# Moving half of the low-part weight splits in the merge chunks from the Vector engine to a negated copy plus an accumulating DMA

A Trainium2 kernel in raw Bass, reviewed for correctness before it was run.

## The reference

~~~python
import math
import jax, jax.numpy as jnp
from jax import lax
import numpy as np
D_MODEL = 2048
BATCH = 1
SEQ = 256
DEPTH = 1
DIFF_V_DIM = 128
DIFF_QK_DIM = 64
DIFF_WIDTH = D_MODEL // 2
DIFF_HEADS = DIFF_WIDTH // DIFF_V_DIM
FOX_HEAD_DIM = 128
FOX_WIDTH = D_MODEL // 2
FOX_HEADS = FOX_WIDTH // FOX_HEAD_DIM
ROPE_THETA = 500000.0
ROPE_DIM = DIFF_QK_DIM // 4
BLOCK_Q = 128
EPS = 1e-6
SPLIT_SIZES = (
    DIFF_HEADS * 2 * DIFF_QK_DIM,
    DIFF_HEADS * 2 * DIFF_QK_DIM,
    DIFF_WIDTH,
    DIFF_WIDTH,
    FOX_WIDTH,
    FOX_WIDTH,
    FOX_WIDTH,
    FOX_WIDTH,
    FOX_HEADS,
    D_MODEL,
    D_MODEL,
)
N_IN = sum(SPLIT_SIZES)
kernel_name = "hybrid_diffattn_fox_gated_block"
def rmsnorm(x, g):
    xf = x.astype(jnp.float32)
    y = xf * lax.rsqrt(jnp.mean(xf * xf, axis=-1, keepdims=True) + EPS)
    return (y * g.astype(jnp.float32)).astype(x.dtype)
def partial_rope(x, pos):
    half = ROPE_DIM // 2
    inv = ROPE_THETA ** (-jnp.arange(half, dtype=jnp.float32) * 2.0 / ROPE_DIM)
    ang = pos.astype(jnp.float32)[:, None] * inv[None, :]
    shape = (1, pos.shape[0]) + (1,) * (x.ndim - 3) + (half,)
    cos = jnp.cos(ang).reshape(shape).astype(x.dtype)
    sin = jnp.sin(ang).reshape(shape).astype(x.dtype)
    x1 = x[..., :half]
    x2 = x[..., half:ROPE_DIM]
    return jnp.concatenate([x1 * cos - x2 * sin, x2 * cos + x1 * sin, x[..., ROPE_DIM:]], axis=-1)
def causal_mask(q0, kend):
    qpos = jnp.arange(q0, q0 + BLOCK_Q)
    kpos = jnp.arange(kend)
    return qpos[:, None] >= kpos[None, :]
def diff_attention(q, k, v, lam):
    S = q.shape[1]
    scale = DIFF_QK_DIM ** -0.5
    outs = []
    for i in range(S // BLOCK_Q):
        q0, q1 = i * BLOCK_Q, (i + 1) * BLOCK_Q
        s = jnp.einsum('bqhmd,bkhmd->bhmqk', q[:, q0:q1], k[:, :q1]).astype(jnp.float32) * scale
        s = jnp.where(causal_mask(q0, q1), s, -jnp.inf)
        p = jax.nn.softmax(s, axis=-1)
        a = p[:, :, 0] - lam * p[:, :, 1]
        outs.append(jnp.einsum('bhqk,bkhd->bqhd', a.astype(v.dtype), v[:, :q1]))
    return jnp.concatenate(outs, axis=1)
def forgetting_attention(q, k, v, log_f):
    S = q.shape[1]
    scale = FOX_HEAD_DIM ** -0.5
    c = jnp.cumsum(log_f, axis=1).transpose(0, 2, 1)
    outs = []
    for i in range(S // BLOCK_Q):
        q0, q1 = i * BLOCK_Q, (i + 1) * BLOCK_Q
        s = jnp.einsum('bqhd,bkhd->bhqk', q[:, q0:q1], k[:, :q1]).astype(jnp.float32) * scale
        s = s + (c[:, :, q0:q1, None] - c[:, :, None, :q1])
        s = jnp.where(causal_mask(q0, q1), s, -jnp.inf)
        p = jax.nn.softmax(s, axis=-1)
        outs.append(jnp.einsum('bhqk,bkhd->bqhd', p.astype(v.dtype), v[:, :q1]))
    return jnp.concatenate(outs, axis=1)
def hybrid_mixer(h, w_in, lq1, lk1, lq2, lk2, g_subln, b_f, w_proj_a, w_proj_b, w_out, layer_idx):
    B, S, _ = h.shape
    pos = jnp.arange(S)
    z = jnp.einsum('bsd,dn->bsn', h, w_in)
    idx = np.cumsum(np.array(SPLIT_SIZES))[:-1].tolist()
    qa, ka, va, ga, qb, kb, vb, gb, fl, ma, mb = jnp.split(z, idx, axis=-1)
    qa = partial_rope(qa.reshape(B, S, DIFF_HEADS, 2, DIFF_QK_DIM), pos)
    ka = partial_rope(ka.reshape(B, S, DIFF_HEADS, 2, DIFF_QK_DIM), pos)
    va = va.reshape(B, S, DIFF_HEADS, DIFF_V_DIM)
    lam_init = 0.8 - 0.6 * math.exp(-0.3 * layer_idx)
    lam = (jnp.exp(jnp.sum(lq1.astype(jnp.float32) * lk1.astype(jnp.float32)))
           - jnp.exp(jnp.sum(lq2.astype(jnp.float32) * lk2.astype(jnp.float32))) + lam_init)
    oa = diff_attention(qa, ka, va, lam)
    oa = rmsnorm(oa, g_subln) * (1.0 - lam_init)
    oa = oa.reshape(B, S, DIFF_WIDTH) * jax.nn.silu(ga)
    ya = jnp.einsum('bsw,wd->bsd', oa, w_proj_a)
    log_f = jax.nn.log_sigmoid((fl + b_f).astype(jnp.float32))
    ob = forgetting_attention(qb.reshape(B, S, FOX_HEADS, FOX_HEAD_DIM),
                              kb.reshape(B, S, FOX_HEADS, FOX_HEAD_DIM),
                              vb.reshape(B, S, FOX_HEADS, FOX_HEAD_DIM), log_f)
    ob = ob.reshape(B, S, FOX_WIDTH) * jax.nn.silu(gb)
    yb = jnp.einsum('bsw,wd->bsd', ob, w_proj_b)
    m = jax.nn.sigmoid(ma) * ya + jax.nn.sigmoid(mb) * yb
    return jnp.einsum('bsd,de->bse', m, w_out)
def setup_inputs(seed: int = 0) -> dict:
    key = jax.random.key(seed)
    ks = jax.random.split(key, 14)
    f32 = jnp.float32
    x = jax.random.normal(ks[0], (BATCH, SEQ, D_MODEL), f32)
    g_norm = 1.0 + 0.02 * jax.random.normal(ks[1], (DEPTH, D_MODEL), f32)
    w_in = jax.random.normal(ks[2], (DEPTH, D_MODEL, N_IN), f32) * D_MODEL ** -0.5
    lambda_q1 = 0.1 * jax.random.normal(ks[3], (DEPTH, DIFF_QK_DIM), f32)
    lambda_k1 = 0.1 * jax.random.normal(ks[4], (DEPTH, DIFF_QK_DIM), f32)
    lambda_q2 = 0.1 * jax.random.normal(ks[5], (DEPTH, DIFF_QK_DIM), f32)
    lambda_k2 = 0.1 * jax.random.normal(ks[6], (DEPTH, DIFF_QK_DIM), f32)
    g_subln = 1.0 + 0.02 * jax.random.normal(ks[7], (DEPTH, DIFF_V_DIM), f32)
    b_forget = jax.random.uniform(ks[8], (DEPTH, FOX_HEADS), f32, minval=1.0, maxval=4.0)
    w_proj_a = jax.random.normal(ks[9], (DEPTH, DIFF_WIDTH, D_MODEL), f32) * DIFF_WIDTH ** -0.5
    w_proj_b = jax.random.normal(ks[10], (DEPTH, FOX_WIDTH, D_MODEL), f32) * FOX_WIDTH ** -0.5
    w_out = jax.random.normal(ks[11], (DEPTH, D_MODEL, D_MODEL), f32) * D_MODEL ** -0.5
    g_final = 1.0 + 0.02 * jax.random.normal(ks[12], (D_MODEL,), f32)
    return {"x": x, "g_norm": g_norm, "w_in": w_in,
            "lambda_q1": lambda_q1, "lambda_k1": lambda_k1,
            "lambda_q2": lambda_q2, "lambda_k2": lambda_k2,
            "g_subln": g_subln, "b_forget": b_forget,
            "w_proj_a": w_proj_a, "w_proj_b": w_proj_b, "w_out": w_out,
            "g_final": g_final}
def reference(x, g_norm, w_in, lambda_q1, lambda_k1, lambda_q2, lambda_k2, g_subln,
              b_forget, w_proj_a, w_proj_b, w_out, g_final):
    for l in range(DEPTH):
        h = rmsnorm(x, g_norm[l])
        x = x + hybrid_mixer(h, w_in[l], lambda_q1[l], lambda_k1[l], lambda_q2[l], lambda_k2[l],
                             g_subln[l], b_forget[l], w_proj_a[l], w_proj_b[l], w_out[l], l)
    return rmsnorm(x, g_final)
_drawn_inputs = setup_inputs
def setup_inputs(seed=0):
    import zlib
    import numpy as np
    out = dict(_drawn_inputs(seed))
    spreads = {}
    factors = {'g_norm': 4.816,
     'lambda_q1': 8.0,
     'lambda_k1': 5.904,
     'lambda_q2': 8.0,
     'lambda_k2': 2.718,
     'g_subln': 8.0,
     'g_final': 2.903}
    for name, (base, spread) in spreads.items():
        noise = np.random.default_rng([zlib.crc32(name.encode()), seed]).standard_normal(out[name].shape)
        drawn = base * np.exp(spread * noise) if base else spread * noise
        out[name] = __import__('jax').numpy.asarray(drawn.astype(out[name].dtype))
    for name, factor in factors.items():
        out[name] = (out[name] * factor).astype(out[name].dtype)
    return out
~~~

## The kernel before

This version passed the check below.

Parts that the change does not touch are left out, as marked.

~~~python
import math
import numpy as np
import concourse.bass as bass
from concourse import mybir
from contextlib import ExitStack
P = 128
D_MODEL = 2048
SEQ = 256
M_TILES = SEQ // P
KT = D_MODEL // P
HEADS = 8
HD = 128
QK = 64
WIDTH = 1024
ROPE_HALF = 8
EPS = 1e-6
NEG = -3.0e38
LAM_INIT = 0.8 - 0.6 * math.exp(-0.3 * 0)
CHUNK = 512
RING = 4
TILES = 8
Z_SLOTS = 3
FL_COLS = 2 * HD + HEADS
SLOT = 1088
FL_COL = 8 * WIDTH
MERGE_COL = FL_COL + HEADS
N_HEADS = 2 * HEADS
MERGE, PROJ, OUT = N_HEADS, N_HEADS + 8, N_HEADS + 12
C_ZERO, C_MASK, C_TRI, C_IDENT, C_ONE = 0, P, 2 * P, 3 * P, 4 * P
C_COS, C_SIN, C_BF, C_GS, C_LAM = 5 * P, 5 * P + 16, 5 * P + 32, 5 * P + 40, 5 * P + 41
C_ALL = C_LAM + 4 * QK
def fill_of(c):
    return c if c < 2 else c + 1
def build(nc, x, xT, g_cols, consts_in, w_main, w_fl, g_final, out):
    fp32 = mybir.dt.float32
    fp32r = mybir.dt.float32r
    ALU = mybir.AluOpType
    ACT = mybir.ActivationFunctionType
    AX = mybir.AxisListType
    x_v = x[0].rearrange("(m p) n -> p m n", p=P)
    out_v = out[0].rearrange("(m p) n -> p m n", p=P)
    c_rows_dram = nc.dram_tensor("c_rows_dram", [HEADS, SEQ], fp32, kind="Internal").ap()
    ctx = ExitStack()
    with ctx:
        def sb(name, shape, dt=fp32):
            return ctx.enter_context(nc.sbuf_tensor(name, shape, dt))
        def bank(name):
            return ctx.enter_context(nc.psum_tensor(name, [P, 512], fp32))
        def sem(name):
            return ctx.enter_context(nc.semaphore(name))
# ... lines 51 to 107 left out
        b_row = consts[:, C_BF:C_BF + HEADS]
        g_sub = consts[:, C_GS:C_GS + 1]
        lam_in = consts[:, C_LAM:C_LAM + 4 * QK].rearrange("p (i d) -> p i d", i=4)
        xT_sb = x_sb[:].rearrange("p (k n) -> p k n", k=KT)
        x_res = x_sb[:].rearrange("p (m n) -> p m n", m=M_TILES)
        x_sq = gates[:, 0, :].rearrange("p (k n) -> p k n", k=KT)
        m_a = z_sb[:, 0]
        m_b = z_sb[:, 1]
        y_sb = gates[:, 0, :].rearrange("p (m n) -> p m n", m=M_TILES)
        yg = gates[:, 1, :].rearrange("p (m n) -> p m n", m=M_TILES)
        square_out = z_sb[:, 2]
        last_hi = oT_hi[:].rearrange("p (t a) n -> p t (a n)", t=4).rearrange("p t (k n) -> p t k n", k=2)
        last_lo = oT_lo[:].rearrange("p (t a) n -> p t (a n)", t=4).rearrange("p t (k n) -> p t k n", k=2)
        Z = [bank(f"Z{i}") for i in range(4)]
        A, B, C, Dk = bank("A"), bank("B"), bank("C"), bank("Dk")
        LAST = ((0, slice(3 * CHUNK, 4 * CHUNK), Z[0]),
                (1, slice(3 * CHUNK, 7 * CHUNK // 2), Z[1]), (1, slice(7 * CHUNK // 2, 4 * CHUNK), A))
        ACT_OUT, DVE_OUT, LAST_OUT = slice(0, 3 * CHUNK // 2), slice(3 * CHUNK // 2, 3 * CHUNK), slice(3 * CHUNK, 4 * CHUNK)
        raw_loaded = [sem(f"raw_loaded{i}") for i in range(RING)]
        first_half = sem("first_half")
        hi_ready, lo_ready, w_used = sem("hi_ready"), sem("lo_ready"), sem("w_used")
        evac = [sem("evac0"), sem("evac1")]
        x_loaded = [sem(f"x_loaded{i}") for i in range(TILES)]
        g_loaded, consts_loaded = sem("g_loaded"), sem("consts_loaded")
        warm_ready = sem("warm_ready")
        xh_ready, xl_ready, x_squared, x_summed = sem("xh_ready"), sem("xl_ready"), sem("x_squared"), sem("x_summed")
        ms_done, ms_ready, rstd_ready = sem("ms_done"), sem("ms_ready"), sem("rstd_ready")
        half_ready, pool_const = sem("half_ready"), sem("pool_const")
        fl_ready, softplus_ready, log_f_ready = sem("fl_ready"), sem("softplus_ready"), sem("log_f_ready")
        c_done, c_nat_ready, cT_done, c_neg_ready = sem("c_done"), sem("c_nat_ready"), sem("cT_done"), sem("c_neg_ready")
        c_stored, rows_loaded = sem("c_stored"), sem("rows_loaded")
        lam_dots, lam_exps, lam_ready = sem("lam_dots"), sem("lam_exps"), sem("lam_ready")
        act_step, dve_step, pool_step = sem("act_step"), sem("dve_step"), sem("pool_step")
        scale_ready, tanh_ready = sem("scale_ready"), sem("tanh_ready")
        rope_ready, bias_ready = sem("rope_ready"), sem("bias_ready")
        qkT_done, qkT_hi_ready, qkT_ready = sem("qkT_done"), sem("qkT_hi_ready"), sem("qkT_ready")
        scores_done, max_ready, exp_done, probs_ready = sem("scores_done"), sem("max_ready"), sem("exp_done"), sem("probs_ready")
        pT_done, pT_ready, o_done = sem("pT_done"), sem("pT_ready"), sem("o_done")
        o_squared, o_ms_ready, o_rstd_ready, og_ready = sem("o_squared"), sem("o_ms_ready"), sem("o_rstd_ready"), sem("og_ready")
        oT_done, oT_hi_ready, oT_lo_ready = sem("oT_done"), sem("oT_hi_ready"), sem("oT_lo_ready")
        merge_ready, m_ready, mT_done = sem("merge_ready"), sem("m_ready"), sem("mT_done")
        mT_hi_ready, mT_lo_ready = sem("mT_hi_ready"), sem("mT_lo_ready")
        xres_loaded, gf_loaded = sem("xres_loaded"), sem("gf_loaded")
        y_squared, yg_ready = sem("y_squared"), sem("yg_ready")
        y_ms_ready, y_rstd_ready = sem("y_ms_ready"), sem("y_rstd_ready")
        out_ready, out_stored = [sem("out_ready0"), sem("out_ready1")], sem("out_stored")
        def width(t):
            return 4 * FL_COLS if 8 <= t < 12 else 2 * CHUNK
        def raw_count(t):
            return 16 * (t // RING + 1)
        def k_view(buf, t, k, n):
            return buf[:, t % RING, 0:k * n].rearrange("p (k n) -> p k n", k=k)
        block = ctx.enter_context(nc.Block())
        @block.sync
        def _(sp):
            def load(t):
                if t >= RING:
                    sp.wait_ge(lo_ready, t - RING + 1)
                src = w_fl[t - 8] if 8 <= t < 12 else w_main[t if t < 8 else t - 4]
                sp.dma_start(w_raw[:, t % RING, 0:width(t)], src).then_inc(raw_loaded[t % RING], 16)
            for t in range(TILES):
                if t >= 4:
                    sp.dma_start(xT_sb[:, 2 * t:2 * t + 2, :], xT[:, 2 * t:2 * t + 2, :]).then_inc(x_loaded[t], 16)
                if t == 0:
                    sp.dma_start(w_raw[:, 0, 0:CHUNK], w_main[0][:, 0:CHUNK]).then_inc(first_half, 16)
                    sp.dma_start(w_raw[:, 0, CHUNK:2 * CHUNK], w_main[0][:, CHUNK:2 * CHUNK]).then_inc(raw_loaded[0], 16)
                else:
                    load(t)
            for t in range(TILES, 8 * OUT):
                load(t)
            sp.wait_ge(oT_done, N_HEADS)
            sp.dma_start(x_res, x_v).then_inc(xres_loaded, 16)
            sp.dma_start(rows[:], g_final.rearrange("(a n) -> a n", a=1).to_broadcast([P, D_MODEL])).then_inc(gf_loaded, 16)
            for t in range(8 * OUT, 8 * OUT + 32):
                load(t)
            for m in range(M_TILES):
                for i, cols in enumerate((DVE_OUT, LAST_OUT)):
                    sp.wait_ge(out_ready[1], 2 * m + i + 1)
                    sp.dma_start(out_v[:, m, cols], yg[:, m, cols]).then_inc(out_stored, 16)
            sp.wait_ge(out_stored, 3 * M_TILES * 16)
        @block.tensor
        def _(pe):
            def split_product(acc, a_hi, a_lo, b_hi, b_lo, first, last):
                pe.matmul(acc, a_hi, b_hi, start=first, stop=False)
                pe.matmul(acc, a_hi, b_lo, start=False, stop=False)
                return pe.matmul(acc, a_lo, b_hi, start=False, stop=last)
            def tile(t, pair, stat_hi, stat_lo, k0, ks, n, first, last):
                pe.wait_ge(hi_ready, t + 1)
                pe.wait_ge(lo_ready, t + 1)
                hi, lo = k_view(w_hi, t, ks, n), k_view(w_lo, t, ks, n)
                for kk in range(ks):
                    for m in range(M_TILES):
                        tok = slice(m * P, (m + 1) * P)
                        mm = split_product(Z[2 * pair + m][:, 0:n], stat_hi[:, k0 + kk, tok], stat_lo[:, k0 + kk, tok],
                                           hi[:, kk], lo[:, kk], first and kk == 0, last and kk == ks - 1)
                mm.then_inc(w_used, 1)
            def banks_free(fill):
                pe.wait_ge(evac[0], fill - 1)
                pe.wait_ge(evac[1], fill - 1)
            def z_tile(c, j):
                tile(8 * c + j, fill_of(c) % 2, hT_hi, hT_lo, 2 * j, 2, CHUNK, j == 0, j == TILES - 1)
            def head_transposes(h):
                if h < HEADS:
                    pe.wait_ge(evac[0], fill_of(h) + 1)
                    pe.wait_ge(evac[1], fill_of(h) + 1)
                else:
                    pe.wait_ge(rope_ready, h - HEADS + 1)
                if h >= 2:
                    pe.wait_ge(og_ready, h - 1)
                for i in range(2):
# ... lines 218 to 221 left out
            def scores(h):
                pe.wait_ge(qkT_ready, h + 1)
                if h >= 2:
                    pe.wait_ge(oT_lo_ready, h - 1)
                parts = [slice(0, P)] if h < HEADS else [slice(0, QK), slice(QK, 2 * QK)]
                for S, part in zip((B, C), parts):
                    pe.matmul(S[:, 0:P], qk0T[part, 0, :], qk0T[part, 1, :], start=True, stop=True)
# ... lines 229 to 232 left out
            def prob_transposes(h):
                if h < HEADS:
                    pe.wait_ge(exp_done, h + 1)
                else:
                    pe.wait_ge(probs_ready, h - HEADS + 1)
                for b in range(3):
# ... lines 239 to 278 left out
            for j in range(TILES):
                hi, lo = k_view(w_hi, j, 2, CHUNK), k_view(w_lo, j, 2, CHUNK)
                for part, (x_part, w_part) in enumerate(((hT_hi, hi), (hT_lo, hi), (hT_hi, lo))):
                    for kk in range(2):
                        if part == 0:
# ... lines 284 to 286 left out
                            else:
                                pe.wait_ge(hi_ready, j + 1)
                        if part == 1:
                            pe.wait_ge(xl_ready, 2 * j + kk + 1)
                        if part == 2 and kk == 0:
                            pe.wait_ge(lo_ready, j + 1)
                        for m in range(M_TILES):
                            mm = pe.matmul(Z[m][:], x_part[:, 2 * j + kk, m * P:(m + 1) * P], w_part[:, kk],
# ... lines 295 to 307 left out
            for j in range(4):
                tile(12 + j, 0, hT_hi, hT_lo, 4 * j, 4, 2 * HD, j == 0, j == 3)
            for c in range(2, PROJ):
                banks_free(fill_of(c))
                for j in range(TILES):
                    z_tile(c, j)
                    if c == 2 and j == 0:
                        pe.wait_ge(log_f_ready, 1)
                        pe.matmul(B[:, 0:HEADS], tri, log_f[:, 0, :], start=True, stop=True)
                        pe.matmul(B[:, HEADS:2 * HEADS], ones, log_f[:, 0, :], start=True, stop=False)
                        pe.matmul(B[:, HEADS:2 * HEADS], tri, log_f[:, 1, :], start=False, stop=True).then_inc(c_done, 1)
                    if c == 2 and j == 1:
                        pe.wait_ge(c_nat_ready, 1)
                        for m in range(M_TILES):
                            mm = pe.matmul(C[0:HEADS, m * P:(m + 1) * P], c_nat[:, m, :], ident, start=True, stop=True)
                        mm.then_inc(cT_done, 1)
                    if c == 2 and j == 5:
                        pe.wait_ge(c_neg_ready, 1)
                    attention(c, j)
            for n in range(4):
                for j in range(TILES):
                    branch = j // 4
                    if j % 4 == 0:
                        banks_free(25 + 2 * n + branch)
                    if n == 0 and j < 4:
                        pe.wait_ge(oT_lo_ready, HEADS + 2 * j + 2)
                    tile(8 * (PROJ + n) + j, 1 - branch, oT_hi, oT_lo, (HEADS if j < 4 else 0) + 2 * (j % 4), 2, CHUNK,
                         j % 4 == 0, j % 4 == 3)
                    if j == 1 and n > 0:
                        merged_transposes(n - 1)
            for n in range(3):
                banks_free(33 + n)
                for j in range(TILES):
                    if n == 0:
                        pe.wait_ge(mT_lo_ready, j + 1)
                    tile(8 * (OUT + n) + j, (33 + n) % 2, hT_hi, hT_lo, 2 * j, 2, CHUNK, j == 0, j == TILES - 1)
                    if n == 0 and j == 1:
                        merged_transposes(3)
            banks_free(36)
            for part, (m, y_cols, acc) in enumerate(LAST):
                tok = slice(m * P, (m + 1) * P)
                n = y_cols.stop - y_cols.start
                cols = slice(y_cols.start - 3 * CHUNK, y_cols.stop - 3 * CHUNK)
                for j in range(TILES):
                    t = 8 * (OUT + 3) + j
                    if part == 0:
                        pe.wait_ge(hi_ready, t + 1)
                        pe.wait_ge(lo_ready, t + 1)
                    hi, lo = (last_hi[:, j], last_lo[:, j]) if j < 4 else (k_view(w_hi, t, 2, CHUNK), k_view(w_lo, t, 2, CHUNK))
                    for kk in range(2):
                        k = 2 * j + kk
                        mm = split_product(acc[:, 0:n], hT_hi[:, k, tok], hT_lo[:, k, tok], hi[:, kk, cols],
                                           lo[:, kk, cols], k == 0, k == KT - 1)
                mm.then_inc(w_used, 1)
        @block.scalar
        def _(act):
            def split(t):
                if t >= RING:
                    act.wait_ge(w_used, t - RING + 1)
                act.wait_ge(raw_loaded[t % RING], raw_count(t))
                n = width(t)
                act.activation(w_hi[:, t % RING, 0:n], w_raw[:, t % RING, 0:n], ACT.Copy).then_inc(hi_ready, 1)
            def evacuate(c):
                act.wait_ge(w_used, 8 * c + 8)
                act.activation(z_sb[:, c % Z_SLOTS, 0], Z[2 * (fill_of(c) % 2)][:], ACT.Copy,
                               scale=rstd[:, 0:1]).then_inc(evac[0], 1)
            def x_part(j):
                act.wait_ge(x_loaded[j], 16)
                for kk in range(2):
                    k = 2 * j + kk
                    act.activation(hT_hi[:, k, :], xT_sb[:, k, :], ACT.Copy, scale=g_col[:, k:k + 1]).then_inc(xh_ready, 1)
            def x_square(j):
                act.activation(x_sq[:, 2 * j:2 * j + 2, :], xT_sb[:, 2 * j:2 * j + 2, :], ACT.Square,
                               scale=D_MODEL ** -0.5).then_inc(x_squared, 1)
            act.dma_start(xT_sb[:, 0:2, :], xT[:, 0:2, :]).then_inc(x_loaded[0], 16)
            act.dma_start(g_col[:], g_cols).then_inc(g_loaded, 16)
            for j in range(1, 4):
                act.dma_start(xT_sb[:, 2 * j:2 * j + 2, :], xT[:, 2 * j:2 * j + 2, :]).then_inc(x_loaded[j], 16)
            act.wait_ge(warm_ready, 1)
            act.activation(table_probe[:], warm[:, 0:1], ACT.Copy)
            act.wait_ge(g_loaded, 16)
            x_part(0)
            act.wait_ge(hi_ready, 1)
            for j in range(1, TILES):
                x_part(j)
# ... lines 393 to 403 left out
            act.wait_ge(fl_ready, 1)
            act.activation(z_sb[:, 1, 0, 0:2 * HD], Z[2][:, 0:2 * HD], ACT.Copy, scale=rstd[:, 0:1]).then_inc(evac[0], 1)
            split(13)
            act.activation(fl_abs[:], fl[:], ACT.Abs).then_inc(act_step, 1)
            act.wait_ge(act_step, 1)
            act.activation(fl_abs[:], fl_abs[:], ACT.Exp, scale=-1.0).then_inc(act_step, 1)
            act.wait_ge(act_step, 2)
            act.activation(fl_abs[:], fl_abs[:], ACT.Ln, bias=1.0).then_inc(softplus_ready, 1)
# ... lines 412 to 417 left out
            act.wait_ge(w_used, 16)
            act.activation(z_sb[:, 1, 0, 2 * HD:4 * HD], Z[0][:, 0:2 * HD], ACT.Copy, scale=rstd[:, 0:1]).then_inc(evac[0], 1)
            def head_qkT(h):
                act.wait_ge(qkT_done, h + 1)
                act.activation(qk0T[:], A[:].rearrange("p (i n) -> p i n", i=2)[:, :, 0:P], ACT.Copy)
                act.activation(qkT_hi[:], A[:, P:4 * P], ACT.Copy).then_inc(qkT_hi_ready, 1)
            def head_pT(h):
                act.wait_ge(pT_done, h + 1)
                act.activation(pT[:], Dk[:, 0:3 * P], ACT.Copy).then_inc(pT_ready, 1)
            def tanh(h):
                act.wait_ge(evac[1], fill_of(h) + 1)
                act.wait_ge(evac[0], fill_of(h) + 1)
                act.activation(gate_tanh[:], z_sb[:, h % Z_SLOTS, :, 3 * HD:4 * HD], ACT.Tanh, scale=0.5).then_inc(tanh_ready, 1)
            def exps(h):
                act.wait_ge(max_ready, h + 1)
# ... lines 433 to 446 left out
            def gated_hi(h):
                branch = h // HEADS
                act.wait_ge(oT_done, h + 1)
                act.wait_ge(scale_ready, 1)
                act.activation(oT_hi[:, h, :], C[:, 0:SEQ], ACT.Copy, scale=o_scale[:, branch:branch + 1]).then_inc(oT_hi_ready, 1)
            def merge_tanh(c):
                act.wait_ge(w_used, 8 * c + 8)
                cols = slice((c - MERGE) * CHUNK, (c - MERGE + 1) * CHUNK)
                for m in range(M_TILES):
                    act.activation(gates[:, m, cols], Z[2 * (fill_of(c) % 2) + m][:], ACT.Tanh,
                                   scale=half_rstd[:, m:m + 1]).then_inc(evac[m], 1)
            act.wait_ge(half_ready, 1)
            for c in range(2, PROJ):
# ... lines 460 to 476 left out
                else:
                    if c == MERGE:
                        act.wait_ge(evac[1], fill_of(MERGE))
                    merge_tanh(c)
            def merged_hi(n):
                act.wait_ge(mT_done, n + 1)
                for b in range(2):
                    act.activation(hT_hi[:, 4 * n + 2 * b:4 * n + 2 * b + 2, :], (A, B)[b][:].rearrange("p (a n) -> p a n", a=2),
                                   ACT.Copy, scale=0.5).then_inc(mT_hi_ready, 1)
            def square(m, piece, cols, residuals):
                act.wait_ge(evac[m], residuals)
                act.activation(square_out[:, m, 0:cols.stop - cols.start], y_sb[:, m, cols], ACT.Square, scale=D_MODEL ** -0.5,
                               accum_out=y_ssq[:, m, piece:piece + 1]).then_inc(y_squared, 1)
            for n in range(4):
                for j in range(TILES):
                    if j == 2 and n > 0:
                        merged_hi(n - 1)
                    split(8 * (PROJ + n) + j + RING)
            for n in range(3):
                for j in range(TILES):
                    if n == 0 and j == 2:
                        merged_hi(3)
                    t = 8 * (OUT + n) + j + RING
                    if n == 2 and j >= 4:
                        act.wait_ge(raw_loaded[t % RING], raw_count(t))
                        act.activation(last_hi[:, j - 4], k_view(w_raw, t, 2, CHUNK), ACT.Copy).then_inc(hi_ready, 1)
                    else:
                        split(t)
                for m in range(M_TILES):
                    square(m, n, slice(n * CHUNK, (n + 1) * CHUNK), 34 + n)
            for j in range(4, TILES):
                t = 8 * (OUT + 3) + j
                act.wait_ge(w_used, t - TILES + 1)
                act.wait_ge(raw_loaded[t % RING], raw_count(t))
                act.activation(k_view(w_hi, t, 2, CHUNK), k_view(w_raw, t, 2, CHUNK), ACT.Copy).then_inc(hi_ready, 1)
            for part, (m, cols, _) in enumerate(LAST):
                piece = 4 if part == 2 else 3
                square(m, piece, cols, 34 + piece)
                if part == 1:
                    continue
                act.wait_ge(yg_ready, 6)
                act.wait_ge(y_rstd_ready, m + 1)
                act.activation(yg[:, m, ACT_OUT], yg[:, m, ACT_OUT], ACT.Copy, scale=rstd[:, m:m + 1]).then_inc(out_ready[0], 1)
                act.wait_ge(out_ready[0], m + 1)
                act.dma_start(out_v[:, m, ACT_OUT], yg[:, m, ACT_OUT]).then_inc(out_stored, 16)
        @block.vector
        def _(dve):
            step = [0]
            def chained(ins):
                step[0] += 1
                ins.then_inc(dve_step, 1)
                dve.wait_ge(dve_step, step[0])
            def counted(ins):
                step[0] += 1
                ins.then_inc(dve_step, 1)
                return step[0]
            def split(t):
                dve.wait_ge(hi_ready, t + 1)
                n = width(t)
                dve.tensor_tensor(w_lo[:, t % RING, 0:n], w_raw[:, t % RING, 0:n], w_hi[:, t % RING, 0:n].bitcast(fp32),
                                  ALU.subtract).then_inc(lo_ready, 1)
            def evacuate(c):
                dve.wait_ge(w_used, 8 * c + 8)
                dve.tensor_scalar(z_sb[:, c % Z_SLOTS, 1], Z[2 * (fill_of(c) % 2) + 1][:], rstd[:, 1:2], None,
                                  ALU.mult).then_inc(evac[1], 1)
            def x_part(j):
                for kk in range(2):
                    k = 2 * j + kk
                    dve.wait_ge(xh_ready, k + 1)
                    dve.scalar_tensor_tensor(hT_lo[:, k, :], xT_sb[:, k, :], g_col[:, k:k + 1], hT_hi[:, k, :].bitcast(fp32),
                                             ALU.mult, ALU.subtract).then_inc(xl_ready, 1)
            def x_sum(j):
                dve.wait_ge(x_squared, j + 1)
                if j > 1:
                    dve.wait_ge(x_summed, j - 1)
                before = x_sq[:, 0:2, :] if j == 1 else x_ssq[:]
                dve.tensor_tensor(x_ssq[:], before, x_sq[:, 2 * j:2 * j + 2, :], ALU.add).then_inc(x_summed, 1)
            dve.memset(warm[:], 0.0).then_inc(warm_ready, 1)
            dve.memset(o_scale[:, 0:1], 0.5)
            dve.wait_ge(g_loaded, 16)
            for j in range(TILES):
                if j == 0:
                    dve.wait_ge(first_half, 16)
                    dve.tensor_copy(w_hi[:, 0, 0:CHUNK], w_raw[:, 0, 0:CHUNK]).then_inc(first_half, 1)
                    dve.wait_ge(raw_loaded[0], 16)
                    dve.tensor_copy(w_hi[:, 0, CHUNK:2 * CHUNK], w_raw[:, 0, CHUNK:2 * CHUNK]).then_inc(hi_ready, 1)
                x_part(j)
                split(j)
# ... lines 565 to 570 left out
            dve.wait_ge(ms_done, 1)
            dve.tensor_scalar(ms[:], A[:, 0:M_TILES], EPS, None, ALU.add).then_inc(ms_ready, 1)
            dve.wait_ge(rstd_ready, 1)
            dve.tensor_scalar(half_rstd[:], rstd[:], 0.5, None, ALU.mult).then_inc(half_ready, 1)
# ... lines 575 to 583 left out
            for i in range(2):
                dve.tensor_tensor_reduce(lam_tmp[:, i], lam_in[:, 2 * i, :], lam_in[:, 2 * i + 1, :], 1.0, 0.0,
                                         ALU.mult, ALU.add, lam_dot[:, i:i + 1]).then_inc(lam_dots, 1)
            split(14)
            dve.wait_ge(softplus_ready, 1)
# ... lines 589 to 598 left out
            def masked_max(h):
# ... lines 600 to 602 left out
                for i in range(1 if h < HEADS else 2):
                    add0, add1 = (bias[:, 0:P], bias[:, P:3 * P]) if h < HEADS else (mask, zero_mask)
                    S = (B, C)[i]
# ... lines 606 to 654 left out
            for c in range(2, PROJ):
                for j in range(TILES):
# ... lines 657 to 671 left out
                    if j == 5:
# ... lines 673 to 676 left out
                        if HEADS <= c - 3 < N_HEADS:
                            dve.wait_ge(o_squared, c - 3 - HEADS + 1)
                            dve.tensor_scalar(o_ms[:], o_ssq[:], 1.0 / HD, EPS, ALU.mult, ALU.add).then_inc(o_ms_ready, 1)
                    if j == 6:
                        if HEADS <= c - 3 < N_HEADS:
# ... lines 682 to 695 left out
            def gate_branch(n, branch, dst):
                dve.wait_ge(w_used, 8 * (PROJ + n) + 4 + 4 * branch)
                cols = slice(n * CHUNK + branch * D_MODEL, (n + 1) * CHUNK + branch * D_MODEL)
                for m in range(M_TILES):
                    dve.scalar_tensor_tensor(dst[:, m, :], gates[:, m, cols], 1.0, Z[2 * (1 - branch) + m][:],
                                             ALU.add, ALU.mult).then_inc(evac[m], 1)
            dve.wait_ge(evac[0], 25)
            dve.wait_ge(evac[1], 25)
            for n in range(4):
# ... lines 705 to 711 left out
                dve.wait_ge(evac[1], 2 * n + 27)
                dve.tensor_tensor(m_a, m_a, m_b, ALU.add).then_inc(m_ready, 1)
            dve.wait_ge(xres_loaded, 16)
            def residual(m, n):
                sl = slice(n * CHUNK, (n + 1) * CHUNK)
                dve.tensor_tensor(y_sb[:, m, sl], Z[2 * ((33 + n) % 2) + m][:], x_res[:, m, sl], ALU.add).then_inc(evac[m], 1)
            for n in range(3):
                for j in range(TILES):
# ... lines 720 to 722 left out
                    if n == 2 and j >= 4:
                        dve.wait_ge(hi_ready, t + 1)
                        dve.tensor_tensor(last_lo[:, j - 4], k_view(w_raw, t, 2, CHUNK), last_hi[:, j - 4].bitcast(fp32),
                                          ALU.subtract).then_inc(lo_ready, 1)
                    else:
                        split(t)
# ... lines 729 to 734 left out
            dve.wait_ge(y_squared, 6)
            dve.tensor_reduce(ms[:], y_ssq[:, :, 0:3], AX.X, ALU.add).then_inc(y_ms_ready, 1)
            dve.wait_ge(y_ms_ready, 1)
            dve.tensor_scalar(y_part[:], ms[:], EPS, None, ALU.add).then_inc(y_ms_ready, 1)
            for part, (m, cols, acc) in enumerate(LAST):
                dve.wait_ge(w_used, 8 * (OUT + 3) + part + 1)
                dve.tensor_tensor(y_sb[:, m, cols], acc[:, 0:cols.stop - cols.start], x_res[:, m, cols],
                                  ALU.add).then_inc(evac[m], 1)
                dve.wait_ge(y_squared, 7 + part)
                dve.wait_ge(y_ms_ready, 2 + part)
                if part == 1:
                    dve.tensor_tensor(y_part[:, 1:2], y_ssq[:, 1, 3:4], y_part[:, 1:2], ALU.add).then_inc(y_ms_ready, 1)
                    continue
                dve.tensor_tensor(ms[:, m:m + 1], y_ssq[:, m, 3 + m:4 + m], y_part[:, m:m + 1], ALU.add).then_inc(y_ms_ready, 1)
                dve.wait_ge(y_rstd_ready, m + 1)
                dve.wait_ge(yg_ready, 6)
# ... lines 751 to 755 left out
        def _(pool):
            step = [0]
            def chained(ins):
                step[0] += 1
                ins.then_inc(pool_step, 1)
                pool.wait_ge(pool_step, step[0])
            pool.memset(neg_half[:], -0.5).then_inc(pool_const, 1)
            pool.wait_ge(hi_ready, 5)
            pool.dma_start(consts[:], consts_in).then_inc(consts_loaded, 16)
            pool.wait_ge(pool_const, 1)
            pool.wait_ge(ms_ready, 1)
            pool.tensor_tensor(rstd[:], ms[:], neg_half[:], ALU.pow).then_inc(rstd_ready, 1)
            pool.wait_ge(c_neg_ready, 1)
            pool.dma_start(c_rows_dram, c_neg[:]).then_inc(c_stored, 16)
            pool.wait_ge(c_stored, 16)
            pool.dma_start(rows[:], c_rows_dram.rearrange("(a h) n -> a (h n)", a=1).to_broadcast([P, HEADS * SEQ])).then_inc(rows_loaded, 16)
            pool.wait_ge(rows_loaded, 16)
            def head_bias(h):
                if h > 0:
                    pool.wait_ge(max_ready, h)
                for m, sl in enumerate((slice(0, P), slice(P, 3 * P))):
                    n = (m + 1) * P
                    step[0] += 1
                    pool.tensor_tensor(bias[:, sl].unsqueeze(1), rows[:].rearrange("p (h n) -> p h n", h=HEADS)[:, h:h + 1, 0:n],
                                       c_nat[:, m, h:h + 1].unsqueeze(2).to_broadcast([P, 1, n]),
                                       ALU.add).then_inc(pool_step, 1)
                pool.wait_ge(pool_step, step[0])
                for sl in (slice(0, P), slice(2 * P, 3 * P)):
                    pool.tensor_tensor(bias[:, sl], bias[:, sl], mask, ALU.add).then_inc(bias_ready, 1)
            def rope(h):
                pool.wait_ge(evac[0], fill_of(h) + 1)
                pool.wait_ge(evac[1], fill_of(h) + 1)
                if h > HEADS:
                    pool.wait_ge(rope_ready, h - HEADS)
                for m in range(M_TILES):
                    blocks = z_sb[:, h % Z_SLOTS, m, 0:4 * QK].rearrange("p (b d) -> p b d", d=QK)
                    x1, x2 = blocks[:, :, 0:ROPE_HALF], blocks[:, :, ROPE_HALF:2 * ROPE_HALF]
                    shape = [P, 4, ROPE_HALF]
                    cos_m, sin_m = (t[:, m, :].unsqueeze(1).to_broadcast(shape) for t in (cos, sin))
                    for i, (u, v) in enumerate(((x1, cos_m), (x2, sin_m), (x2, cos_m), (x1, sin_m))):
                        ins = pool.tensor_tensor(rope_t[:, i, m], u, v, ALU.mult)
                chained(ins)
                for m in range(M_TILES):
                    blocks = z_sb[:, h % Z_SLOTS, m, 0:4 * QK].rearrange("p (b d) -> p b d", d=QK)
                    x1, x2 = blocks[:, :, 0:ROPE_HALF], blocks[:, :, ROPE_HALF:2 * ROPE_HALF]
                    pool.tensor_tensor(x1, rope_t[:, 0, m], rope_t[:, 1, m], ALU.subtract)
                    ins = pool.tensor_tensor(x2, rope_t[:, 2, m], rope_t[:, 3, m], ALU.add)
                ins.then_inc(rope_ready, 1)
            for c in range(2, PROJ):
                if 0 <= c - 2 < HEADS:
                    head_bias(c - 2)
                if HEADS <= c - 1 < N_HEADS:
                    rope(c - 1)
                if HEADS <= c - 3 < N_HEADS:
                    pool.wait_ge(o_ms_ready, c - 3 - HEADS + 1)
                    pool.tensor_tensor(o_rstd[:], o_ms[:], neg_half[:], ALU.pow).then_inc(o_rstd_ready, 1)
            pool.wait_ge(gf_loaded, 16)
            for n in range(3):
                sl = slice(n * CHUNK, (n + 1) * CHUNK)
                for m in range(M_TILES):
                    pool.wait_ge(evac[m], 34 + n)
                    pool.tensor_tensor(yg[:, m, sl], y_sb[:, m, sl], rows[:, sl], ALU.mult).then_inc(yg_ready, 1)
            for m in range(M_TILES):
                pool.wait_ge(y_ms_ready, 2 * m + 3)
                pool.tensor_tensor(rstd[:, m:m + 1], ms[:, m:m + 1], neg_half[:, m:m + 1], ALU.pow).then_inc(y_rstd_ready, 1)
def laid_out(w, width, ks):
    k, n = w.shape[0] // P, w.shape[1]
    v = w.reshape(k // ks, ks, P, n // width, width)
    return v.transpose(3, 0, 2, 1, 4).reshape(-1, P, ks * width)
def kernel(x, g_norm, w_in, lambda_q1, lambda_k1, lambda_q2, lambda_k2, g_subln, b_forget,
           w_proj_a, w_proj_b, w_out, g_final):
    import concourse.bacc as bacc
    from concourse.bass_utils import run_bass_kernel_spmd
    x, g_norm, w_in, g_subln, b_forget, w_proj_a, w_proj_b, w_out, g_final = (
        np.asarray(a) for a in (x, g_norm, w_in, g_subln, b_forget, w_proj_a, w_proj_b, w_out, g_final))
# ... lines 831 to 849 left out
    w_fl = laid_out(np.concatenate([by_head[1][:, 0:2 * HD], w[:, FL_COL:FL_COL + HEADS]], axis=1), FL_COLS, 4)
    parts = [laid_out(by_head[0], CHUNK, 2), laid_out(by_head[1][:, 2 * HD:], 2 * HD, 4)]
    parts += [laid_out(by_head[h], CHUNK, 2) for h in range(2, N_HEADS)]
    parts.append(laid_out(w[:, MERGE_COL:], CHUNK, 2))
    proj = [laid_out(p[0], CHUNK, 2).reshape(4, 4, P, 2 * CHUNK) for p in (w_proj_a, w_proj_b)]
    parts.append(np.concatenate(proj, axis=1).reshape(-1, P, 2 * CHUNK))
    parts.append(laid_out(w_out[0], CHUNK, 2))
# ... lines 857 to 860 left out
    for name, value in named.items():
        a = np.ascontiguousarray(value, dtype=np.float32)
        arrays[f"in_{name}"] = a
        args.append(nc.dram_tensor(f"in_{name}", a.shape, mybir.dt.from_np(a.dtype), kind="ExternalInput").ap())
    args.append(nc.dram_tensor("out_y", (1, SEQ, D_MODEL), mybir.dt.float32, kind="ExternalOutput").ap())
# ... lines 866 to 869 left out
~~~

## The change

The kernel splits each fp32 weight tile into a rounded high part and a low remainder so that three fp32r products recover the precision. For the odd tiles of the merge columns, the remainder no longer comes from a Vector subtract. The Scalar engine writes the negated rounded weight into `w_lo`, and a GpSimd DMA adds the original weight from DRAM on top, leaving weight minus high part. This takes 32 large subtracts off the Vector engine, and the raw ring slot of such a tile is released by the Scalar engine's progress instead of the Vector engine's.

~~~diff
--- before.py
+++ after.py
@@ -125,8 +125,9 @@
         ACT_OUT, DVE_OUT, LAST_OUT = slice(0, 3 * CHUNK // 2), slice(3 * CHUNK // 2, 3 * CHUNK), slice(3 * CHUNK, 4 * CHUNK)
         raw_loaded = [sem(f"raw_loaded{i}") for i in range(RING)]
         first_half = sem("first_half")
         hi_ready, lo_ready, w_used = sem("hi_ready"), sem("lo_ready"), sem("w_used")
+        neg_ready, lo_added = sem("neg_ready"), [sem("lo_added0"), sem("lo_added1")]
         evac = [sem("evac0"), sem("evac1")]
         x_loaded = [sem(f"x_loaded{i}") for i in range(TILES)]
         g_loaded, consts_loaded = sem("g_loaded"), sem("consts_loaded")
         warm_ready = sem("warm_ready")
@@ -152,18 +153,26 @@
         y_ms_ready, y_rstd_ready = sem("y_ms_ready"), sem("y_rstd_ready")
         out_ready, out_stored = [sem("out_ready0"), sem("out_ready1")], sem("out_stored")
         def width(t):
             return 4 * FL_COLS if 8 <= t < 12 else 2 * CHUNK
+        def added(t):
+            return 8 * MERGE <= t < 8 * PROJ and t % 2 == 1
+        def lo_count(t):
+            return sum(not added(i) for i in range(t + 1))
+        def add_count(t):
+            return sum(added(i) for i in range(t + 1))
         def raw_count(t):
             return 16 * (t // RING + 1)
         def k_view(buf, t, k, n):
             return buf[:, t % RING, 0:k * n].rearrange("p (k n) -> p k n", k=k)
         block = ctx.enter_context(nc.Block())
         @block.sync
         def _(sp):
             def load(t):
-                if t >= RING:
-                    sp.wait_ge(lo_ready, t - RING + 1)
+                if t >= RING and added(t - RING):
+                    sp.wait_ge(hi_ready, t - RING + 1)
+                elif t >= RING:
+                    sp.wait_ge(lo_ready, lo_count(t - RING))
                 src = w_fl[t - 8] if 8 <= t < 12 else w_main[t if t < 8 else t - 4]
                 sp.dma_start(w_raw[:, t % RING, 0:width(t)], src).then_inc(raw_loaded[t % RING], 16)
             for t in range(TILES):
                 if t >= 4:
@@ -192,9 +201,12 @@
                 pe.matmul(acc, a_hi, b_lo, start=False, stop=False)
                 return pe.matmul(acc, a_lo, b_hi, start=False, stop=last)
             def tile(t, pair, stat_hi, stat_lo, k0, ks, n, first, last):
                 pe.wait_ge(hi_ready, t + 1)
-                pe.wait_ge(lo_ready, t + 1)
+                if added(t):
+                    pe.wait_ge(lo_added[t % RING // 2], 16 * ((add_count(t) + 1) // 2))
+                else:
+                    pe.wait_ge(lo_ready, lo_count(t))
                 hi, lo = k_view(w_hi, t, ks, n), k_view(w_lo, t, ks, n)
                 for kk in range(ks):
                     for m in range(M_TILES):
                         tok = slice(m * P, (m + 1) * P)
@@ -351,9 +363,9 @@
                 for j in range(TILES):
                     t = 8 * (OUT + 3) + j
                     if part == 0:
                         pe.wait_ge(hi_ready, t + 1)
-                        pe.wait_ge(lo_ready, t + 1)
+                        pe.wait_ge(lo_ready, lo_count(t))
                     hi, lo = (last_hi[:, j], last_lo[:, j]) if j < 4 else (k_view(w_hi, t, 2, CHUNK), k_view(w_lo, t, 2, CHUNK))
                     for kk in range(2):
                         k = 2 * j + kk
                         mm = split_product(acc[:, 0:n], hT_hi[:, k, tok], hT_lo[:, k, tok], hi[:, kk, cols],
@@ -366,8 +378,10 @@
                     act.wait_ge(w_used, t - RING + 1)
                 act.wait_ge(raw_loaded[t % RING], raw_count(t))
                 n = width(t)
                 act.activation(w_hi[:, t % RING, 0:n], w_raw[:, t % RING, 0:n], ACT.Copy).then_inc(hi_ready, 1)
+                if added(t):
+                    act.activation(w_lo[:, t % RING, 0:n], w_raw[:, t % RING, 0:n], ACT.Copy, scale=-1.0).then_inc(neg_ready, 1)
             def evacuate(c):
                 act.wait_ge(w_used, 8 * c + 8)
                 act.activation(z_sb[:, c % Z_SLOTS, 0], Z[2 * (fill_of(c) % 2)][:], ACT.Copy,
                                scale=rstd[:, 0:1]).then_inc(evac[0], 1)
@@ -530,8 +544,10 @@
                 step[0] += 1
                 ins.then_inc(dve_step, 1)
                 return step[0]
             def split(t):
+                if added(t):
+                    return
                 dve.wait_ge(hi_ready, t + 1)
                 n = width(t)
                 dve.tensor_tensor(w_lo[:, t % RING, 0:n], w_raw[:, t % RING, 0:n], w_hi[:, t % RING, 0:n].bitcast(fp32),
                                   ALU.subtract).then_inc(lo_ready, 1)
@@ -805,8 +821,13 @@
                 if 0 <= c - 2 < HEADS:
                     head_bias(c - 2)
                 if HEADS <= c - 1 < N_HEADS:
                     rope(c - 1)
+                for t in range(8 * c, 8 * c + 8):
+                    if added(t):
+                        pool.wait_ge(neg_ready, add_count(t))
+                        pool.dma_start(w_lo[:, t % RING, 0:2 * CHUNK], w_main[t - 4],
+                                       accum_op=ALU.add).then_inc(lo_added[t % RING // 2], 16)
                 if HEADS <= c - 3 < N_HEADS:
                     pool.wait_ge(o_ms_ready, c - 3 - HEADS + 1)
                     pool.tensor_tensor(o_rstd[:], o_ms[:], neg_half[:], ALU.pow).then_inc(o_rstd_ready, 1)
             pool.wait_ge(gf_loaded, 16)
~~~

## The check

The check is the build for the chip, then a run in the instruction-level simulator with its race detector on. The run must end, and the outputs must be finite and agree with the reference within bounds. The ways it can end:

A. it passes
B. a data race: two accesses to the same memory (SBUF, PSUM or DRAM) that nothing orders, a PSUM bank conflict among them
C. a semaphore race: a wait that different increments can meet, or an increment or clear that is not ordered with a wait and can change what the wait sees
D. deadlock or hang: instructions wait on each other for ever, whether the build finds the cycle, the simulator stops, or the run times out
E. NaN or inf turns up in an output or on the way
F. wrong values: finite, but they differ from the reference by more than the check allows
G. a read of memory that was never written or still holds another tile's data, or an access out of bounds
H. the build refuses the kernel: no space, an operand or instruction that the hardware rules do not allow, or a check of the builder such as low-precision accumulation
I. the chip stops the program with an error

## The review, before the run

**Range and counts.** `added(t)` selects odd t from 129 to 191, which is 32 tiles. `lo_ready` now rises once per tile that is not added. `lo_count(128)` is 129 and `lo_count(130)` is 130, which matches `split` in the Vector block returning early for added tiles. The waits in `load`, `tile` and the last output part all use `lo_count`. Earlier waits such as `pe.wait_ge(lo_ready, j + 1)` concern tiles below 129 and are unchanged.

**`lo_added`.** Tile 129 has slot 1, so semaphore 0 and target 16. Tile 131 has slot 3, semaphore 1, target 16. Tile 133 returns to semaphore 0 with `add_count` 3 and target 32. Two DMAs never share a semaphore in flight: the add for 133 needs `neg(133)`, which follows `w_used >= 130`, and PE finishes 129 only after its own `lo_added` wait. Safe.

**`w_lo`.** The negated copy follows `act.wait_ge(w_used, t - RING + 1)`, so PE has finished with the slot. The DMA follows `pool.wait_ge(neg_ready, add_count(t))`, and PE follows the DMA's full count. The Vector write for tile 193 follows `hi_ready >= 194`, which itself follows `w_used >= 190`. Ordered throughout.

**`w_raw`.** This place deserves the least trust. The Scalar engine now reads a raw slot twice:

- `act.activation(w_hi..., w_raw..., ACT.Copy).then_inc(hi_ready, 1)`
- `act.activation(w_lo..., w_raw..., ACT.Copy, scale=-1.0).then_inc(neg_ready, 1)`

The refill of that slot is released by `sp.wait_ge(hi_ready, t - RING + 1)`, which is signalled by the first read alone.

For tile 129 in slot 1, `load(133)` waits for `hi_ready >= 130`. The high copy of 129 reaches that value. SP may then start writing `w_raw[:, 1]` while the negated copy of 129 has still to read it.

No other wait closes this. SP never waits on `neg_ready` or `lo_added`. Its previous wait, in `load(132)`, is `lo_ready >= 129`, which covers tile 128 only. In the old version `lo_ready` covered the last raw reader, the Vector subtract, which itself followed the high copy. Scalar program order does not help, because the signal leaves on completion of the first instruction.

The timing makes the overlap real. The high copy of 129 is held by `w_used >= 126`, so SP, four tiles ahead, is probably already waiting on it. By the Trainium skill's ScalarE page, a 1024-element ACTIVATE takes about 1 µs. The DMA's latency may keep the values right by luck, but the write and the read have no ordering edge. The pattern repeats for all 32 added tiles, up to `load(195)`.

**Deadlock.** At c=16 Pool runs `rope(15)`, then waits for the negated copies of 129 to 135. The last is made at Scalar step c=16, j=3, if splits run `RING` tiles ahead as in the later loops. `o_ms_ready` for head 13 comes at Vector j=5, so Pool reaches its `pow` in time. Besides Pool's own earlier work (`rope_ready`), `rope(15)` needs only the evacuation of chunk 15, apparently done at the end of the Scalar and Vector chunk loops. No cycle found.

**Build.** The add accumulates, and its destination is apparently fp32r from an fp32 source. The skill's DMA page puts both accumulate and cast on the GpSimd queue, which this code uses. A refusal of the two combined is a small risk. Rows are 1024 elements, under the 2048 limit for an accumulate.

**Indices and numerics.** `w_main[t - 4]` matches `load`. Sign-symmetric rounding gives −hi, and w − hi is the same remainder as before. Every slot is fully written before it is read.

Chances: A 6%, B 78%, C 2%, D 3%, E 1%, F 2%, G 1%, H 6%, I 1%.

Forecast: B

## The result

The version failed with a data race.

~~~text
RaceCondition: Single-core race (core 0)
WRITE(w_raw) without proper synchronization with prior op READ(w_raw) which is Activation instruction #290, but this WRITE is only synchronized with Activation instructions through #289. The current op is SDMA packets on HWDGE queue of SP (qSPDynamicHW) engines 0,1,2,3,4,5,6,7,8,9,10,11,12,13,14,15 (#138 on engine 0).
Prior Instruction I-5590 : ACT Activation out=[dt.float32r@w_lo_set+1088:[[4352, 128], [1, 1024]]] in=[dt.float32@w_raw_set+1088:[[4352, 128], [1, 1024]], 0, -1, 0] func=ActivationFunctionType.Copy  update:S[neg_ready]++1
Current Instruction I-320 :  SP DMACopy wait:S[hi_ready]>=130 out=[dt.float32@w_raw_set+1088:[[4352, 128], [1, 1024]]] in=[dt.float32@in_w_main_set+16908288:[[1024, 128], [1, 1024]]] queue=qSPDynamicHW mode=Copy oob_is_err=True cce_op=AluOpType.bypass single_packet=False ant_dge_precooked=True  update:S[raw_loaded1]+=16
~~~

## The repair

A later version passed the same check. Against the failing version:

~~~diff
--- before.py
+++ after.py
@@ -163,19 +163,19 @@
         def raw_count(t):
             return 16 * (t // RING + 1)
         def k_view(buf, t, k, n):
             return buf[:, t % RING, 0:k * n].rearrange("p (k n) -> p k n", k=k)
         block = ctx.enter_context(nc.Block())
         @block.sync
         def _(sp):
             def load(t):
                 if t >= RING and added(t - RING):
-                    sp.wait_ge(hi_ready, t - RING + 1)
+                    sp.wait_ge(neg_ready, add_count(t - RING))
                 elif t >= RING:
                     sp.wait_ge(lo_ready, lo_count(t - RING))
                 src = w_fl[t - 8] if 8 <= t < 12 else w_main[t if t < 8 else t - 4]
                 sp.dma_start(w_raw[:, t % RING, 0:width(t)], src).then_inc(raw_loaded[t % RING], 16)
             for t in range(TILES):
                 if t >= 4:
                     sp.dma_start(xT_sb[:, 2 * t:2 * t + 2, :], xT[:, 2 * t:2 * t + 2, :]).then_inc(x_loaded[t], 16)
                 if t == 0:
                     sp.dma_start(w_raw[:, 0, 0:CHUNK], w_main[0][:, 0:CHUNK]).then_inc(first_half, 16)
@@ -811,31 +811,34 @@
                     for i, (u, v) in enumerate(((x1, cos_m), (x2, sin_m), (x2, cos_m), (x1, sin_m))):
                         ins = pool.tensor_tensor(rope_t[:, i, m], u, v, ALU.mult)
                 chained(ins)
                 for m in range(M_TILES):
                     blocks = z_sb[:, h % Z_SLOTS, m, 0:4 * QK].rearrange("p (b d) -> p b d", d=QK)
                     x1, x2 = blocks[:, :, 0:ROPE_HALF], blocks[:, :, ROPE_HALF:2 * ROPE_HALF]
                     pool.tensor_tensor(x1, rope_t[:, 0, m], rope_t[:, 1, m], ALU.subtract)
                     ins = pool.tensor_tensor(x2, rope_t[:, 2, m], rope_t[:, 3, m], ALU.add)
                 ins.then_inc(rope_ready, 1)
+            def add_low(tiles):
+                for t in tiles:
+                    if added(t):
+                        pool.wait_ge(neg_ready, add_count(t))
+                        pool.dma_start(w_lo[:, t % RING, 0:2 * CHUNK], w_main[t - 4],
+                                       accum_op=ALU.add).then_inc(lo_added[t % RING // 2], 16)
             for c in range(2, PROJ):
                 if 0 <= c - 2 < HEADS:
                     head_bias(c - 2)
                 if HEADS <= c - 1 < N_HEADS:
                     rope(c - 1)
-                for t in range(8 * c, 8 * c + 8):
-                    if added(t):
-                        pool.wait_ge(neg_ready, add_count(t))
-                        pool.dma_start(w_lo[:, t % RING, 0:2 * CHUNK], w_main[t - 4],
-                                       accum_op=ALU.add).then_inc(lo_added[t % RING // 2], 16)
+                add_low(range(8 * c + 4, 8 * c + 10))
                 if HEADS <= c - 3 < N_HEADS:
                     pool.wait_ge(o_ms_ready, c - 3 - HEADS + 1)
                     pool.tensor_tensor(o_rstd[:], o_ms[:], neg_half[:], ALU.pow).then_inc(o_rstd_ready, 1)
+                add_low(range(8 * c + 10, 8 * c + 12))
             pool.wait_ge(gf_loaded, 16)
             for n in range(3):
                 sl = slice(n * CHUNK, (n + 1) * CHUNK)
                 for m in range(M_TILES):
                     pool.wait_ge(evac[m], 34 + n)
                     pool.tensor_tensor(yg[:, m, sl], y_sb[:, m, sl], rows[:, sl], ALU.mult).then_inc(yg_ready, 1)
             for m in range(M_TILES):
                 pool.wait_ge(y_ms_ready, 2 * m + 3)
                 pool.tensor_tensor(rstd[:, m:m + 1], ms[:, m:m + 1], neg_half[:, m:m + 1], ALU.pow).then_inc(y_rstd_ready, 1)
~~~

## Which parts matter

Each of these was run through the same check:

- only the part of the repair at lines 172 to 172 (from `sp.wait_ge(hi_ready, t - RING + 1)`) of the failing version: passed the check
- only the part of the repair at lines 820 to 820 (from `for c in range(2, PROJ):`) of the failing version: failed with a data race, as before

## Why

**The lines.** An added tile now has two Scalar reads of its raw slot. In `split`, the high copy reads `w_raw[:, t % RING, 0:n]` and ends in `.then_inc(hi_ready, 1)`. The new negated copy then reads the same bytes and ends in `.then_inc(neg_ready, 1)`. The refill of that slot is released by `sp.wait_ge(hi_ready, t - RING + 1)`, which counts only the first read.

**The message, decoded.** The writing instruction waits on `S[hi_ready]>=130`, so t - 4 + 1 = 130 and t = 133. Its source offset 16908288 equals 129 × 128 × 1024, which is `w_main[129]`, the block `load(133)` fetches through `w_main[t - 4]`. Its target `w_raw_set+1088` is slot 1, since `SLOT` is 1088, and 133 % 4 = 1. The unordered read has scale -1, writes `w_lo_set+1088` and updates `neg_ready`. It is the negated copy of tile 129, the first tile for which `added` holds.

**The order of events.**
1. Scalar finishes the high copy of 129, and `hi_ready` reaches 130. The message's Activation #289 is the last that the write is ordered after.
2. SP's wait in `load(133)` is met, and the DMA may write slot 1.
3. The negated copy, Activation #290, comes next on Scalar and reads slot 1. Nothing orders it against that DMA.

SP's preceding wait, in `load(132)`, is `lo_ready >= 129`. That covers tile 128 and says nothing about 129's second read. In the version before, the last raw reader was the Vector subtract, which itself waits for `hi_ready`, so waiting on `lo_ready` covered both readers.

**The repair.** `sp.wait_ge(neg_ready, add_count(t - RING))` releases the refill on the last reader. For `load(133)` the target is `add_count(129)` = 1. Every added tile gives one `neg_ready` increment, in tile order. The high copy stands earlier on the same Scalar queue, and the passing run accepts that order. The accumulating DMA takes its source from `w_main` in DRAM, so it adds no reader of `w_raw`. This line alone passed the check. It is a cure and not a silencing, because it adds exactly the missing edge.

**The rest of the repair.** `add_low` and its two calls move the accumulating DMAs within Pool's program. Tiles 129 and 131 are now queued in the trip c = 15 instead of c = 16, and in each of the trips c = 15 to 18 one add now stands after the `o_ms_ready` wait, where before all adds of a trip stood ahead of it. The part at line 820 alone, by its place apparently the definition of `add_low` without its calls, failed as before, so it does not test the move. Since line 172 alone passed, no Pool edit is needed for the check.

**Not settled.** The run stopped at this first report, so it shows the race for tile 129 only; by the code the same gap recurs for each of the 32 added tiles. No run shows whether values would have been wrong, or what moving the adds does to the time.

## On a chip

It could do harm on a chip: the negated copy of a tile could read some weights of the tile four later, leaving a wrong low part in `w_lo` with no error. By the Trainium skill's ScalarE and DMA pages, the negated copy of 1024 elements takes about 1 µs, while a DMA from the SP queue can deliver its first byte after about 0.6 µs. Whether the two really overlap was not run on a chip.

## The review in hindsight

The review was right, and named the buffer, both instructions and the first tile. The deciding step was to list the Scalar engine's two raw reads with their semaphores and compare them with the release: "which is signalled by the first read alone." It then looked for another edge and closed that search with "SP never waits on `neg_ready` or `lo_added`", and with the `load(132)` wait that covers only tile 128. The numbers it worked out, `load(133)` and `hi_ready >= 130` on slot 1, agree with the tool's message. The doubt about the build, an accumulate into an fp32r destination, was rightly kept small: the version with line 172 alone changed keeps the same accumulating DMA and passed.

## What to carry to other kernels

When a change adds a second reader of a ring slot, find the wait that lets the slot be refilled and check that it covers the completion of every reader, the new one included. A semaphore raised by the first of two instructions on one engine says nothing about the second, even when they stand next to each other. When work moves from one engine to another, list the readers of each source buffer again, because the old release may have been right only for the old last reader.
